# A change to a kernel

A Trainium2 kernel in raw Bass. Each change is traced through the code before it is run; then its result is given, and at the end why.

## The inputs

From the reference program:

~~~python
D_MODEL = 1024
BATCH = 1
SEQ = 256
DEPTH = 1
HEAD_DIM = 64
DIFF_WIDTH = D_MODEL // 2
DIFF_V_DIM = 2 * HEAD_DIM
N_DIFF_HEADS = DIFF_WIDTH // DIFF_V_DIM
MOBA_WIDTH = D_MODEL - DIFF_WIDTH
N_MOBA_HEADS = MOBA_WIDTH // HEAD_DIM
MIX_WIDTH = DIFF_WIDTH + MOBA_WIDTH
DQ_COLS = N_DIFF_HEADS * 2 * HEAD_DIM
DK_COLS = N_DIFF_HEADS * 2 * HEAD_DIM
DV_COLS = N_DIFF_HEADS * DIFF_V_DIM
MQ_COLS = N_MOBA_HEADS * HEAD_DIM
MK_COLS = N_MOBA_HEADS * HEAD_DIM
MV_COLS = N_MOBA_HEADS * HEAD_DIM
IN_WIDTH = DQ_COLS + DK_COLS + DV_COLS + MQ_COLS + MK_COLS + MV_COLS
Q_BLOCK = 128
MOBA_Q_BLOCK = 64
MOBA_BLOCK = 256
MOBA_TOPK = 3
N_BUCKETS = 32
MAX_DISTANCE = 128
N_BIAS_HEADS = N_DIFF_HEADS + N_MOBA_HEADS
N_GROUPS = 4
EXPERTS_PER_GROUP = 8
N_EXPERTS = N_GROUPS * EXPERTS_PER_GROUP
EXPERT_TOPK = 2
EXPERT_FF = D_MODEL // 2
EPS = 1e-6
NEG = -1e30
kernel_name = "hymba_diff_moba_hmoe_block"
_drawn_inputs = setup_inputs
def setup_inputs(seed: int = 0) -> dict:
    key = jax.random.key(seed)
    ks = jax.random.split(key, 24)
    f32 = jnp.float32
    nrm = lambda k, shape, s: jax.random.normal(k, shape, f32) * s
    gain = lambda k, shape: 1.0 + 0.05 * jax.random.normal(k, shape, f32)
    d = D_MODEL
    return {
        "x": nrm(ks[0], (BATCH, SEQ, d), 1.0),
        "c": nrm(ks[1], (BATCH, d), 1.0),
        "w_ada": nrm(ks[2], (DEPTH, d, 6 * d), 0.5 * d ** -0.5),
        "b_ada": nrm(ks[3], (DEPTH, 6 * d), 0.01),
        "pre_mix_gain": gain(ks[4], (DEPTH, d)),
        "post_mix_gain": gain(ks[5], (DEPTH, d)),
        "pre_ffn_gain": gain(ks[6], (DEPTH, d)),
        "post_ffn_gain": gain(ks[7], (DEPTH, d)),
        "w_in": nrm(ks[8], (DEPTH, d, IN_WIDTH), d ** -0.5),
        "lambda_q1": nrm(ks[9], (DEPTH, HEAD_DIM), 0.1),
        "lambda_k1": nrm(ks[10], (DEPTH, HEAD_DIM), 0.1),
        "lambda_q2": nrm(ks[11], (DEPTH, HEAD_DIM), 0.1),
        "lambda_k2": nrm(ks[12], (DEPTH, HEAD_DIM), 0.1),
        "diff_head_gain": gain(ks[13], (DEPTH, DIFF_V_DIM)),
        "w_out": nrm(ks[14], (DEPTH, MIX_WIDTH, d), MIX_WIDTH ** -0.5),
        "rel_bias": nrm(ks[15], (N_BUCKETS, N_BIAS_HEADS), 0.5),
        "w_group": nrm(ks[16], (DEPTH, d, N_GROUPS), d ** -0.5),
        "b_group": nrm(ks[17], (DEPTH, N_GROUPS), 0.01),
        "w_expert": nrm(ks[18], (DEPTH, d, N_EXPERTS), d ** -0.5),
        "b_expert": nrm(ks[19], (DEPTH, N_EXPERTS), 0.01),
        "w_gate": nrm(ks[20], (DEPTH, N_EXPERTS, d, EXPERT_FF), d ** -0.5),
        "w_up": nrm(ks[21], (DEPTH, N_EXPERTS, d, EXPERT_FF), d ** -0.5),
        "w_down": nrm(ks[22], (DEPTH, N_EXPERTS, EXPERT_FF, d), EXPERT_FF ** -0.5),
    }
def setup_inputs(seed=0):
    import zlib
    import numpy as np
    out = dict(_drawn_inputs(seed))
    spreads = {}
    factors = {'post_ffn_gain': 4.15,
     'lambda_q1': 8.0,
     'lambda_k1': 2.767,
     'b_group': 3.262,
     'b_expert': 2.959}
    for name, (base, spread) in spreads.items():
        noise = np.random.default_rng([zlib.crc32(name.encode()), seed]).standard_normal(out[name].shape)
        drawn = base * np.exp(spread * noise) if base else spread * noise
        out[name] = jnp.asarray(drawn.astype(out[name].dtype))
    for name, factor in factors.items():
        out[name] = (out[name] * factor).astype(out[name].dtype)
    return out
~~~

## The kernel

This version passes the check below. Parts that the changes do not touch are left out, as marked.

~~~python
import math
from contextlib import ExitStack
import concourse.bass as bass
from concourse import mybir
P = 128
SEQ, D = 256, 1024
TT = SEQ // P
DC = D // P
HEAD = 64
N_DIFF, N_MOBA = 4, 8
N_BIAS = N_DIFF + N_MOBA
PAIRS = N_DIFF + N_MOBA // 2
N_BUCKETS, MAX_DISTANCE = 32, 128
N_GROUPS, PER_GROUP = 4, 8
N_EXPERTS = N_GROUPS * PER_GROUP
FF = D // 2
FC = FF // P
EPS, NEG = 1e-6, -1e30
LAMBDA_INIT = 0.8 - 0.6 * math.exp(-0.3 * 0)
UW = 2048
RING = 12
AHEAD = 2
IN_FLIGHT = 3
HALF = 512
UPE = 6
UPT = 2 * UPE
SLOTS = 64
PASSES = SEQ // SLOTS
TURNS = N_EXPERTS // 2
# ... lines 30 to 35 stand in the diff
    units = halves[0] + halves[1]
    ada2 = [("ada", a, k) for a in (1, 2) for k in range(DC)]
    between = (3, 2, 3, 8)
    for b in range(2, 6):
        units += [("win", b, 0), ("win", b, 1)]
        units += ada2[:between[b - 2]]
        ada2 = ada2[between[b - 2]:]
    return units + [("wout", u, 0) for u in (2, 3, 0, 1)]
UNITS = prologue_units()
BASE = len(UNITS)
UNIT_AT = {u: n for n, u in enumerate(UNITS)}
ADA_ORDER = [u for u in UNITS if u[0] == "ada"]
def slot_of(n):
    return n % RING
def uses_of(n):
    return n // RING + 1
def buckets():
# ... lines 53 to 59 left out
    for d in range(SEQ):
# ... lines 61 to 65 left out
def build(nc, x, c, w_ada, b_ada, pre_mix_gain, post_mix_gain, pre_ffn_gain, post_ffn_gain, w_in,
# ... lines 67 to 71 left out
    with ctx:
        def sb(name, shape, dt=f32, at=ctx):
            return at.enter_context(nc.sbuf_tensor(name, shape, dt))
        def sem(name):
            return ctx.enter_context(nc.semaphore(name))
        W = [sb(f"W{slot}", [P, UW]) for slot in range(RING)]
        X = sb("X", [P, TT, D])
        Hn = sb("Hn", [P, TT, D])
        G2 = sb("G2", [P, D])
# ... lines 81 to 87 stand in the diff
        shcol = sb("shcol", [P, DC])
        cS = sb("cS", [P, DC])
        st = sb("st", [P, 64])
        epsb = sb("epsb", [P, 1])
        hgain = sb("hgain", [P, 1])
        wr = sb("wr", [P, DC, N_GROUPS + N_EXPERTS])
        brow = sb("brow", [1, N_GROUPS + N_EXPERTS])
# ... lines 95 to 107 left out
        m16 = sb("m16", [P, TT, N_EXPERTS], bf16)
        early = ExitStack()
        toe = sb("toe", [P, N_BIAS, SEQ], at=early)
        S = sb("S", [P, 2, 2, 3 * P], at=early)
        PT = sb("PT", [P, 2, 3 * P], at=early)
        tabT = sb("tabT", [N_BIAS, N_BUCKETS], at=early)
        line = sb("line", [N_BIAS, 3 * P], at=early)
# ... lines 115 to 138 stand in the diff
        OUT = PS[:, 0:4, :].rearrange("p (t n) f -> p t (n f)", t=TT)
# ... lines 140 to 146 stand in the diff
        c_mm, gain_mm, gcol_ready, scale_mm, scale_ready, shift_mm, shift_ready, hT_act, hT_dve = (
            sem(n) for n in ("c_mm", "gain_mm", "gcol_ready", "scale_mm", "scale_ready", "shift_mm", "shift_ready", "hT_act", "hT_dve"))
        xT_mm = sem("xT_mm")
        x_in = [sem(f"x_in{t}") for t in range(TT)]
        c_in, ada_b_in, ada_b_rest, pre_gain_in, gain_in, tab_in, lam_in = (
            sem(n) for n in ("c_in", "ada_b_in", "ada_b_rest", "pre_gain_in", "gain_in", "tab_in", "lam_in"))
        router_in, hgain_in, line_out, toe_in = (sem(n) for n in ("router_in", "hgain_in", "line_out", "toe_in"))
        mod_zero, rest_zero, consts, table_set, pool_step = (sem(n) for n in ("mod_zero", "rest_zero", "consts", "table_set", "pool_step"))
        c_silu, mod_mm, mod_row = (sem(n) for n in ("c_silu", "mod_mm", "mod_row"))
        stat_sq, stat_std, stat_inv = sem("stat_sq"), sem("stat_std"), sem("stat_inv")
        h_ready, hT_mm, hT_ready = sem("h_ready"), sem("hT_mm"), sem("hT_ready")
        proj_ready, lam_sum, lam_exp, lam_ready = (sem(n) for n in ("proj_ready", "lam_sum", "lam_exp", "lam_ready"))
        score_mm, score_read, negmax, exp_ready, prob_ready = (sem(n) for n in ("score_mm", "score_read", "negmax", "exp_ready", "prob_ready"))
        pt_mm, pt_ready, pv_mm, y_ready = (sem(n) for n in ("pt_mm", "pt_ready", "pv_mm", "y_ready"))
        sq_mm, rms_ready, inv_rms, diag_ready, rms_mm, ydiff_ready = (
            sem(n) for n in ("sq_mm", "rms_ready", "inv_rms", "diag_ready", "rms_mm", "ydiff_ready"))
        out_mm, x2_ready, logit_mm, dve_step = (sem(n) for n in ("out_mm", "x2_ready", "logit_mm", "dve_step"))
        group_sub, group_exp, pair_sub, pair_exp = (sem(n) for n in ("group_sub", "group_exp", "pair_sub", "pair_exp"))
        gate_turned = sem("gate_turned")
        out_half, y_sq, y_sum, h_half = sem("out_half"), sem("y_sq"), sem("y_sum"), sem("h_half")
        first_onehot, gates_ready, pg_filled = (sem(n) for n in ("first_onehot", "gates_ready", "pg_filled"))
        routed, pos_mm, placed = (sem(n) for n in ("routed", "pos_mm", "placed"))
        unit_used = [sem("even_used"), sem("odd_used")]
        onehot_ready, prep_mm, gather_mm, scatT_ready, xt_act, xt_dve = (
            sem(n) for n in ("onehot_ready", "prep_mm", "gather_mm", "scatT_ready", "xt_act", "xt_dve"))
        gu_read, gt_mm, silu_ready, hid_ready = (sem(n) for n in ("gu_read", "gt_mm", "silu_ready", "hid_ready"))
        zero_ready, part_ready, rest_ready, h3_ready = (
            sem(n) for n in ("zero_ready", "part_ready", "rest_ready", "h3_ready"))
        yh_ready, yl_ready, scat_mm = sem("yh_ready"), sem("yl_ready"), sem("scat_mm")
        gu_half, yh_half, yl_half = sem("gu_half"), sem("yh_half"), sem("yl_half")
        down_half = [sem("even_down_half"), sem("odd_down_half")]
        cur_ready, pass_shift, final_row, stored = sem("cur_ready"), sem("pass_shift"), sem("final_row"), sem("stored")
        final_scaled = sem("final_scaled")
        gained, warm = sem("gained"), sem("warm")
# ... lines 181 to 189 left out
        def by_twos(eng, two):
            two(0)
            with eng.Fori(1, LAST_TWO) as i:
                two(i)
            two(LAST_TWO)
        def spread_columns(v):
            return v.rearrange("p e (t o) -> p t e o", o=1).to_broadcast([P, TT, 2, SLOTS])
        def most_tokens(eng):
            eng.wait_ge(placed, 1)
            return eng.value_load(maxcnt[0:1, 0:1], min_val=0, max_val=SEQ)
        def more_passes(eng, most, one_pass, p=1):
            with eng.If(most > SLOTS * p):
# ... lines 202 to 207 left out
        def turns_before(i, odd, p):
            return i * 2 + (odd + TURNS * p)
        def units_before(i, odd, p, u):
            return i * (2 * UPE) + (UPE * odd + u + TURNS * UPE * p)
        def turn_in_pass(i, odd):
            return odd if isinstance(i, int) and i == 0 else 2
        def is_last(i, odd):
            return isinstance(i, int) and i == LAST_TWO and odd == 1
# ... lines 216 to 229 stand in the diff
            eng.wait_ge(unit_used[1], units)
        def unit_source(e, u):
            if u < 4:
                w = (w_gate, w_up)[u // 2]
                v = w.rearrange("l e (h p k) f -> h (l e) p (k f)", p=P, h=2)[u % 2]
            else:
                v = w_down.rearrange("l e (h p k) f -> h (l e) p (k f)", p=P, h=2)[u - 4]
            return v[bass.ds(e, 1)].rearrange("a p f -> (a p) f")
        @block.sync
        def _(sp):
            def load(n, source):
                k = source.shape[1]
                sp.dma_start(W[slot_of(n)][:].rearrange("p (k f) -> p k f", k=k), source).then_inc(unit_in[slot_of(n)], 16)
            def wait_reader(n):
                kind, a, b = UNITS[n]
                if kind == "first":
                    sp.wait_ge(first_used, FIRST_DONE[a, b])
                    if a == 1:
                        sp.wait_ge(scale_mm, b // 2 + 1)
                elif kind == "ada":
                    sp.wait_ge(ada_used, ADA_ORDER.index(UNITS[n]) + 1)
                elif kind == "win":
                    sp.wait_ge(win_used, 2 * (a + 1))
                else:
                    sp.wait_ge(out_mm, TT)
            for n, (kind, a, b) in enumerate(UNITS):
                if n >= RING:
                    wait_reader(n - RING)
                    sp.wait_ge(unit_in[slot_of(n - IN_FLIGHT)], 16 * uses_of(n - IN_FLIGHT))
                elif n >= AHEAD:
                    sp.wait_ge(unit_in[n - AHEAD], 16)
                if kind == "first":
                    at = a * D + b // 2 * HALF
                    rows = w_ada[0].rearrange("(k p) n -> p k n", p=P)[:, 4 * (b % 2):4 * (b % 2) + 4, at:at + HALF]
                    for pair, landed in ((0, first_in[n]), (1, unit_in[n])):
                        sp.dma_start(W[n][:, 2 * pair * HALF:2 * (pair + 1) * HALF].rearrange("p (k f) -> p k f", k=2),
                                     rows[:, 2 * pair:2 * pair + 2, :]).then_inc(landed, 16)
                elif kind == "ada":
                    load(n, w_ada[0, b * P:(b + 1) * P, a * UW:(a + 1) * UW].rearrange("p (k f) -> p k f", k=1))
                elif kind == "win":
# ... lines 270 to 272 left out
            def fetch(v, e, into, landed):
                sp.dma_start(into[:], unit_source(e, v // 2)).then_inc(landed, 16)
            def stream(p):
                first = TURNS * UPE * p
                for v in range(UPT):
                    if p == 0 and v in SPARES:
                        sp.wait_ge(pt_mm, PAIRS)
                        if v > SPARES[1]:
                            sp.wait_ge(pv_mm, PAIRS)
                            sp.wait_ge(gained, 2)
                        fetch(v, v % 2, V[SPARES.index(v)], spare_in[v])
                        continue
                    if p == 0:
                        wait_reader(BASE + v - RING)
                    else:
                        sp.wait_ge(unit_used[v % 2], first - UPE + v // 2 + 1)
                    fetch(v, v % 2, W[slot_of(BASE + v)], unit_in[slot_of(BASE + v)])
                if p == 0:
# ... lines 291 to 301 stand in the diff
            stream(0)
            more_passes(sp, most_tokens(sp), stream)
            out_v = out[0].rearrange("(t p) d -> p t d", p=P)
            for part in range(2 * TT):
                t, cols = part // 2, slice(part % 2 * 512, part % 2 * 512 + 512)
                sp.wait_ge(final_row, part + 1)
                sp.dma_start(out_v[:, t, cols], Hn[:, t, cols]).then_inc(stored, 16)
            sp.wait_ge(stored, 16 * 2 * TT)
        @block.gpsimd
        def _(pool):
            def on_all(row, n):
                return bass.AP(row.tensor, row.offset, [[0, P], [1, n]])
            nc.gpsimd.memset(ones[:], 1.0).then_inc(pool_step, 1)
            nc.gpsimd.memset(epsb[:], EPS).then_inc(consts, 1)
            pool.wait_ge(pool_step, 1)
            nc.gpsimd.affine_select(out=ident[:], in_=ones[:], compare_op=ALU.is_equal, fill=0.0, base=0,
# ... lines 318 to 324 stand in the diff
            nc.gpsimd.memset(S[:, 0, 0, 0:2 * P], 0.0).then_inc(bank_zero, 1)
            nc.gpsimd.memset(MOD[:, 2 * D:], 0.0).then_inc(rest_zero, 1)
            nc.gpsimd.memset(line[:], NEG).then_inc(pool_step, 1)
            pool.wait_ge(pool_step, 2)
            pool.wait_ge(tab_in, 16)
            spread = buckets()
            for lo, hi, b in spread:
                nc.gpsimd.tensor_scalar(line[:, P - 1 + lo:P + hi], ones[0:N_BIAS, 0:1].to_broadcast([N_BIAS, hi - lo + 1]),
# ... lines 333 to 336 left out
            pool.wait_ge(unit_in[slot_of(UNIT_AT["win", 2, 1])], 16 * uses_of(UNIT_AT["win", 2, 1]))
            pool.dma_start(toe[:], bass.AP(line_dram.tensor, 0, [[1, P], [3 * P, N_BIAS], [1, SEQ]])).then_inc(toe_in, 16)
            pool.wait_ge(unit_in[slot_of(UNIT_AT["win", 5, 1])], 16 * uses_of(UNIT_AT["win", 5, 1]))
            with nc.allow_non_contiguous_dma(reason="router columns"):
                pool.dma_start(gain[:, 1, :], on_all(post_mix_gain, D)).then_inc(gain_in, 16)
                pool.dma_start(gain[:, 2, :], on_all(pre_ffn_gain, D)).then_inc(gain_in, 16)
                pool.dma_start(G2[:], on_all(post_ffn_gain, D)).then_inc(gain_in, 16)
# ... lines 344 to 348 left out
            nc.gpsimd.tensor_copy(ident16[:], ident[:]).then_inc(consts, 1)
# ... lines 350 to 356 left out
            nc.gpsimd.tensor_tensor(diag, ident[:].rearrange("p (o q) -> p o q", o=1).to_broadcast([P, n, P]),
                                    st[:, 56:56 + n].rearrange("p (n o) -> p n o", o=1).to_broadcast([P, n, P]),
# ... lines 359 to 361 left out
            nc.gpsimd.tensor_tensor(MOD[:, 2 * D:3 * D], MOD[:, 2 * D:3 * D], gain[:, 1, :], ALU.mult).then_inc(gained, 1)
            pool.wait_ge(mod_row, 3)
            nc.gpsimd.tensor_tensor(MOD[:, 4 * D:5 * D], MOD[:, 4 * D:5 * D], gain[:, 2, :], ALU.mult).then_inc(gained, 1)
            pool.wait_ge(mod_row, 4)
            nc.gpsimd.tensor_tensor(G2[:], G2[:], MOD[:, 5 * D:], ALU.mult).then_inc(gained, 1)
            def column(turn, buf):
                nc.gpsimd.tensor_copy(cur[:, buf, :, :], PG[:, bass.ds(turn * 2, 2), 0, :]).then_inc(cur_ready, 1)
            def prepare(turn, buf, m, n):
                pool.wait_ge(cur_ready, m)
                if not isinstance(n, int) or n:
                    pool.wait_ge(onehot_ready, n * ONEHOTS)
                if not (isinstance(turn, int) and turn == TURNS - 1):
# ... lines 374 to 380 stand in the diff
                at = TURNS * p
                if p == 0:
                    pool.wait_ge(placed, 1)
                    nc.gpsimd.tensor_copy(cur[:, 1, :, :], PG[:, 2:4, 0, :]).then_inc(cur_ready, 2)
                    pool.wait_ge(gates_ready, 1)
                    nc.gpsimd.tensor_copy(cur16[:, 0, :, :, :], PG[:, 0:2, 1:4, :]).then_inc(onehot_ready, ONEHOTS)
                else:
                    pool.wait_ge(pass_shift, p)
                    pool.wait_ge(prep_mm, TURNS * p)
                    pool.wait_ge(cur_ready, at)
                    column(0, 0)
                    prepare(0, 0, at + 1, TURNS * p)
                prepare(1, 1, at + 2, TURNS * p + 1)
                with pool.Fori(1, LAST_TWO) as i:
                    for odd in (0, 1):
                        n = turns_before(i, odd, p)
                        pool.wait_ge(prep_mm, n - 1)
                        prepare(i * 2 + odd, odd, i * 2 + (odd + 1 + at), n)
                for odd in (0, 1):
                    n = turns_before(LAST_TWO, odd, p)
                    pool.wait_ge(prep_mm, n - 1)
                    prepare(2 * LAST_TWO + odd, odd, 2 * LAST_TWO + odd + 1 + at, n)
            all_passes(pool, one_pass)
        @block.scalar
        def _(act):
            def broadcast(row, n):
                return bass.AP(row.tensor, row.offset, [[0, P], [1, n]])
            with nc.allow_non_contiguous_dma(reason="small columns"):
                act.dma_start(cR, c.rearrange("b (k p) -> (b k) p", p=P)).then_inc(c_in, 16)
                act.dma_start(gainR, pre_mix_gain.rearrange("b (k p) -> (b k) p", p=P)).then_inc(pre_gain_in, 16)
                act.dma_start(scaleR, b_ada[:, D:2 * D].rearrange("b (k p) -> (b k) p", p=P)).then_inc(ada_b_in, 16)
                act.dma_start(shiftR, b_ada[:, 0:D].rearrange("b (k p) -> (b k) p", p=P)).then_inc(ada_b_in, 16)
# ... lines 413 to 418 left out
                act.dma_start(MOD[0:1, 2 * D:], b_ada[:, 2 * D:]).then_inc(ada_b_rest, 16)
                act.wait_ge(gain_mm, 1)
                nc.scalar.copy(gcols[:], PS[:, 1, 0:DC]).then_inc(gcol_ready, 1)
            def root_mean(n, source, squares):
                nc.scalar.activation(squares, source, ACT.Square, accum_out=st[:, n:n + 1]).then_inc(stat_sq, 1)
                act.wait_ge(stat_sq, n + 1)
                nc.scalar.activation(st[:, n:n + 1], st[:, n:n + 1], ACT.Sqrt, bias=epsb[:], scale=1.0 / D).then_inc(stat_std, 1)
            act.wait_ge(consts, 1)
            nc.scalar.activation(st[:, 14:15], epsb[:], ACT.Sqrt).then_inc(warm, 1)
            for t in range(TT):
                act.wait_ge(x_in[t], 16)
                root_mean(t, X[:, t, :], Hn[:, t, :])
            for t in range(TT):
                act.wait_ge(stat_inv, t + 1)
                nc.scalar.mul(Hn[:, t, :], X[:, t, :], st[:, 48 + t:49 + t]).then_inc(h_ready, 1)
            act.wait_ge(xT_mm, 2 * TT)
            for half in range(2):
# ... lines 436 to 439 left out
                for k in (4 * half, 4 * half + 1):
                    nc.scalar.activation(hT[:, k, :], PS[:, 4 + k // 2, (k % 2) * SEQ:(k % 2 + 1) * SEQ], ACT.Identity,
                                         bias=shcol[:, k:k + 1], scale=scol[:, k:k + 1]).then_inc(hT_act, 1)
            def projection(half):
# ... lines 444 to 446 left out
                if b in (2, 5):
                    nc.scalar.copy(Hn[:, h, (b // 3) * 512:(b // 3) * 512 + 512], bank).then_inc(proj_ready, 1)
                else:
                    chunk = {0: 0, 1: 4, 3: 8, 4: 12}[b] + 2 * h
                    bank = bank.rearrange("p (s t) -> p s t", t=SEQ)
# ... lines 452 to 467 left out
            def outputs(g):
                act.wait_ge(pv_mm, g + 1)
                y = PS[:, value_bank(g), 0:SEQ]
                nc.scalar.copy(qkT[:, output_chunk(g), :], y).then_inc(y_ready, 1)
                if g < N_DIFF:
                    nc.scalar.activation(sq[:, g * SEQ:(g + 1) * SEQ], y, ACT.Square).then_inc(y_ready, 1)
# ... lines 474 to 498 left out
            def mod_row_copy(part):
                act.wait_ge(mod_mm, part - 1)
                into = MOD[:, part * D:(part + 1) * D]
# ... lines 502 to 526 left out
            def first_part(t):
                act.wait_ge(h_ready, 3 + t)
                nc.scalar.copy(H3[:, 0, t, :], Hn[:, t, :]).then_inc(part_ready, 1)
            def half_square(n, source, half):
                cols = slice(half * FF, half * FF + FF)
                nc.scalar.activation(sq[:, cols], source[:, cols], ACT.Square, accum_out=st[:, 16 + n:17 + n]).then_inc(stat_sq if half else y_sq, 1)
            def half_root(n, count):
                act.wait_ge(y_sum, count)
                nc.scalar.activation(st[:, n:n + 1], st[:, n:n + 1], ACT.Sqrt, bias=epsb[:], scale=1.0 / D).then_inc(stat_std, 1)
# ... lines 536 to 555 left out
            for t in range(TT):
                act.wait_ge(rest_ready, t + 1)
                nc.scalar.copy(H3[:, 1, t, :], Hn[:, t, :]).then_inc(part_ready, 1)
# ... lines 559 to 564 left out
            def one_pass(p):
                if p:
                    act.wait_ge(scat_mm, TURNS * p)
                def output_high(buf, units):
                    both_used(act, units)
                    nc.scalar.mul(YH[:], PS[:, 2:4, :].rearrange("p b f -> p (b f)"),
                                  gcol[:, buf:buf + 1]).then_inc(yh_ready, 1)
# ... lines 572 to 574 left out
                def gate_half(n):
                    both_used(act, n * UPE + 2)
                    nc.scalar.copy(GU[:, 0:FF], PS[:, 0, :]).then_inc(gu_half, 1)
                def up_half(n):
                    both_used(act, n * UPE + 4)
                    nc.scalar.copy(GU[:, FF:2 * FF], PS[:, 1, :]).then_inc(gu_read, 1)
                def last_output(half, units):
# ... lines 582 to 586 left out
                    nc.scalar.mul(YH[:, half * FF:(half + 1) * FF], PS[:, 2 + half, :], gcol[:, 1:2]).then_inc(yh_ready if half else yh_half, 1)
# ... lines 588 to 590 left out
                def slots(n, buf, used, bank=0):
# ... lines 592 to 594 left out
                    nc.scalar.copy(ST[:, buf, :], PS[:, bank, :].bitcast(bf16)[:, 0:SEQ]).then_inc(scatT_ready, 1)
                    for which in (0, 1):
                        rows = slice(which * SLOTS, (which + 1) * SLOTS)
                        nc.scalar.copy(gcol[rows, buf:buf + 1], PS[rows, bank, SEQ + which:SEQ + which + 1]).then_inc(scatT_ready, 1)
# ... lines 599 to 624 left out
            act.wait_ge(scat_mm, TURNS)
# ... lines 626 to 629 left out
        def _(dve):
# ... lines 631 to 635 left out
            def ada(n):
                _, a, k = ADA_ORDER[n]
                at = UNIT_AT[ADA_ORDER[n]]
                dve.wait_ge(unit_in[slot_of(at)], 16 * uses_of(at))
# ... lines 640 to 645 left out
            def first(part, k, half, begin=0, end=HALF):
                at = UNIT_AT["first", part, 2 * half + k // 4]
                dve.wait_ge((unit_in if k % 4 > 1 else first_in)[at], 16)
# ... lines 649 to 698 left out
            def scores(g):
# ... lines 700 to 703 left out
                for t, cols, j in ((0, slice(0, P), slice(P - 1, None, -1)), (1, slice(P, 3 * P), slice(2 * P - 1, None, -1))):
                    if g < N_DIFF:
                        bias = toe[:, g:g + 1, j].to_broadcast([P, 2, cols.stop - cols.start])
# ... lines 707 to 714 left out
            def probabilities(g):
# ... lines 716 to 722 left out
                for t, cols in ((0, slice(0, P)), (1, slice(P, 3 * P))):
                    for m in range(2):
# ... lines 725 to 731 left out
                        elif m == 1:
# ... lines 733 to 752 left out
            dve.wait_ge(gained, 3)
            dve.wait_ge(stat_sq, 3)
            link(nc.vector.tensor_tensor(Hn[:, 0, :], OUT[:, 0, :], MOD[:, 2 * D:3 * D], ALU.mult))
            inverse(2)
            dve.wait_ge(stat_inv, 3)
            nc.vector.scalar_tensor_tensor(X[:, 0, :], Hn[:, 0, :], st[:, 50:51], X[:, 0, :], ALU.mult, ALU.add).then_inc(x2_ready, 1)
            dve.wait_ge(x2_ready, 1)
            link(nc.vector.tensor_tensor(Hn[:, 0, :], X[:, 0, :], MOD[:, 4 * D:5 * D], ALU.mult))
            inverse(3)
            dve.wait_ge(stat_inv, 4)
            nc.vector.scalar_tensor_tensor(Hn[:, 0, :], Hn[:, 0, :], st[:, 51:52], MOD[:, 3 * D:4 * D],
                                           ALU.mult, ALU.add).then_inc(h_ready, 1)
            def row_half(half):
                return slice(half * FF, half * FF + FF)
# ... lines 767 to 771 left out
            def scaled_out(half):
                dve.wait_ge(stat_sq if half else y_sq, 5 if half else 1)
                cols = row_half(half)
                return nc.vector.tensor_tensor(Hn[:, 1, cols], OUT[:, 1, cols], MOD[:, 2 * D + half * FF:2 * D + half * FF + FF], ALU.mult)
# ... lines 776 to 780 left out
            for half in range(2):
                cols = row_half(half)
                nc.vector.scalar_tensor_tensor(X[:, 1, cols], Hn[:, 1, cols], st[:, 52:53], X[:, 1, cols],
                                               ALU.mult, ALU.add).then_inc(x2_ready, 1)
            for half in range(2):
                cols = row_half(half)
                dve.wait_ge(x2_ready, 2 + half)
                link(nc.vector.tensor_tensor(Hn[:, 1, cols], X[:, 1, cols], MOD[:, 4 * D + half * FF:4 * D + half * FF + FF], ALU.mult))
# ... lines 789 to 791 left out
            for half in range(2):
                cols = row_half(half)
                nc.vector.scalar_tensor_tensor(Hn[:, 1, cols], Hn[:, 1, cols], st[:, 53:54], MOD[:, 3 * D + half * FF:3 * D + half * FF + FF],
                                               ALU.mult, ALU.add).then_inc(h_ready if half else h_half, 1)
            for t in range(TT):
                dve.wait_ge(hT_mm, 2 * (t + 1))
                dve.wait_ge(part_ready, t + 1)
                nc.vector.tensor_tensor(Hn[:, t, :], Hn[:, t, :], H3[:, 0, t, :], ALU.subtract).then_inc(rest_ready, 1)
            nc.vector.memset(GU[:, 0:256], 0.0).then_inc(zero_ready, 1)
            def last_part(t):
                dve.wait_ge(part_ready, TT + t + 1)
                nc.vector.tensor_tensor(H3[:, 2, t, :], Hn[:, t, :], H3[:, 1, t, :], ALU.subtract).then_inc(h3_ready, 1)
# ... lines 804 to 809 left out
            def spread(v, n):
                return v.rearrange("p (t o) -> p t o", o=1).to_broadcast([P, TT, n])
# ... lines 812 to 825 left out
            link(nc.vector.tensor_tensor(R[4].rearrange("p t (g j) -> p t g j", g=N_GROUPS),
                                         E.rearrange("p t (g j) -> p t g j", g=N_GROUPS),
                                         g4(3).rearrange("p t (g o) -> p t g o", o=1).to_broadcast([P, TT, N_GROUPS, PER_GROUP]),
# ... lines 829 to 833 left out
            nc.vector.tensor_tensor(d, m2, m1, ALU.subtract).then_inc(pair_sub, 1)
            o2 = first_of(R[7], m2, 8, N_EXPERTS)
            nc.vector.tensor_tensor(m16[:], o1, o2, ALU.add).then_inc(routed, 1)
            dve.wait_ge(pg_filled, 1)
            dve.wait_ge(routed, 1)
            dve.wait_ge(pos_mm, 1)
            place = PS[:, 1, 0:TT * N_EXPERTS].rearrange("p (t n) -> p t n", t=TT)
# ... lines 841 to 847 stand in the diff
                dve.wait_ge(group_exp, 1)
                link(nc.vector.tensor_reduce(gw, g4(0), AX.X, ALU.add))
                link(nc.vector.reciprocal(gw, gw))
                dve.wait_ge(pair_exp, 1)
                link(nc.vector.tensor_scalar(t1, d, 1.0, None, ALU.add))
                link(nc.vector.reciprocal(t1, t1))
                link(nc.vector.tensor_tensor(t1, t1, gw, ALU.mult))
# ... lines 855 to 865 left out
            def one_pass(p):
                if p:
                    dve.wait_ge(scat_mm, TURNS * p)
                    dve.wait_ge(onehot_ready, ONEHOTS * TURNS * p)
                    nc.vector.tensor_scalar(PG[:, :, 0, :], PG[:, :, 0, :], -float(SLOTS), None, ALU.add).then_inc(pass_shift, 1)
                def output_low(buf, done):
                    dve.wait_ge(yh_ready, done)
                    nc.vector.scalar_tensor_tensor(YL[:], PS[:, 2:4, :].rearrange("p b f -> p (b f)"), gcol[:, buf:buf + 1],
                                                   YH[:].bitcast(f32), ALU.mult, ALU.subtract).then_inc(yl_ready, 1)
                def last_output(half, done):
                    cols = slice(half * FF, (half + 1) * FF)
# ... lines 877 to 882 left out
                def tokens(n, begun):
                    if begun:
                        both_used(dve, n * UPE - 2)
# ... lines 886 to 892 left out
                def two(i):
                    for odd in (0, 1):
# ... lines 895 to 899 left out
                        elif not p:
# ... lines 901 to 906 left out
                last_output(0, TURNS * (p + 1))
                last_output(1, TURNS * (p + 1))
                if p:
                    dve.wait_ge(scat_mm, TURNS * (p + 1))
# ... lines 911 to 913 left out
            dve.wait_ge(scat_mm, TURNS)
            nc.vector.tensor_tensor(Hn[:, 1, :], ACC[:, 1, :], G2[:], ALU.mult).then_inc(final_scaled, 1)
            dve.wait_ge(stat_sq, 7)
            link(nc.vector.tensor_tensor(Hn[:, 0, :], ACC[:, 0, :], G2[:], ALU.mult))
            dve.wait_ge(final_scaled, 1)
            for t in range(TT):
                inverse(6 + t)
                dve.wait_ge(stat_inv, 7 + t)
                for half in range(2):
                    cols = slice(half * 512, half * 512 + 512)
                    nc.vector.scalar_tensor_tensor(Hn[:, t, cols], Hn[:, t, cols], st[:, 54 + t:55 + t], X[:, t, cols],
                                                   ALU.mult, ALU.add).then_inc(final_row, 1)
        @block.tensor
        def _(pe):
            def arrived(unit):
                at = UNIT_AT[unit]
                pe.wait_ge(unit_in[slot_of(at)], 16 * uses_of(at))
# ... lines 931 to 935 left out
            def mod_parts(a):
                return [MOD[:, a * D + 512 * b:a * D + 512 * b + 512] for b in range(2)]
            def column(out, rows, gate):
                pe.wait_ge(gate, 16)
                return nc.tensor.matmul(out, rows, ident[0:DC, 0:DC], start=True, stop=True)
            column(PS[:, 0, 0:DC], cR, c_in).then_inc(c_mm, 1)
            column(PS[:, 1, 0:DC], gainR, pre_gain_in).then_inc(gain_mm, 1)
            def transpose_h(t, before_h, bank):
                pe.wait_ge(h_ready, before_h + t + 1)
                for half in range(2):
                    for k in range(4):
                        last = nc.tensor.transpose(PS[:, bank + 2 * t + half, k * P:(k + 1) * P],
                                                   Hn[:, t, (4 * half + k) * P:(4 * half + k + 1) * P], ident[:])
                    last.then_inc(hT_mm, 1)
            def add_rows(out, part, k):
                return nc.tensor.matmul(out, MOD[:, part * D + k * P:part * D + (k + 1) * P], ones[:, 0:1],
                                        start=False, stop=True, skip_group_check=True)
            def scale_columns(half):
                if half == 0:
                    pe.wait_ge(ada_b_in, 32)
                nc.tensor.matmul(PS[:, 2, 0:4], scaleR, ident[0:DC, 4 * half:4 * half + 4], start=True, stop=True)
                if half == 0:
                    pe.wait_ge(c_silu, 1)
                    for k in ON_TENSOR:
                        at = UNIT_AT["first", 1, k // 4]
                        pe.wait_ge(unit_in[at], 16)
                        for col in range(4):
                            nc.tensor.matmul(PS[:, 2, col:col + 1], W[at][:, k % 4 * HALF + col * P:k % 4 * HALF + (col + 1) * P], cS[:, k:k + 1],
# ... lines 964 to 968 left out
            def shift_columns(half):
                pe.wait_ge(scale_ready, half + 1)
                for chunk in range(2):
                    at = 4 * half + 2 * chunk
                    nc.tensor.matmul(PS[:, 3 - chunk, 0:2], shiftR, ident[0:DC, at:at + 2], start=True, stop=True)
# ... lines 974 to 981 left out
            def half_projection(b, upper, slices):
                arrived(("win", b, upper))
                w = W[slot_of(UNIT_AT["win", b, upper])]
                for s in slices:
                    for k in range(4 * upper, 4 * upper + 4):
# ... lines 987 to 989 left out
                        last = nc.tensor.matmul(PS[:, projection_bank(b, s // 2), (s % 2) * SEQ:(s % 2 + 1) * SEQ], w[:, c0:c0 + P], hT[:, k, :],
# ... lines 991 to 994 left out
            for t in range(TT):
                pe.wait_ge(h_ready, t + 1)
                for half in range(2):
                    for k in range(4 * half, 4 * half + 4):
                        last = nc.tensor.transpose(PS[:, 4 + k // 2, (k % 2) * SEQ + t * P:(k % 2) * SEQ + (t + 1) * P],
# ... lines 1000 to 1067 left out
            def weigh_values(g):
# ... lines 1069 to 1076 left out
                if g < N_DIFF:
                    jobs = [(0, slice(0, P), Hn[:, 0, g * P:(g + 1) * P], Hn[:, 1, g * P:(g + 1) * P])]
                else:
                    jobs = []
                    for m in range(2):
                        c0 = 512 + (2 * (g - N_DIFF) + m) * HEAD
                        jobs.append((m, slice(64 * m, 64 * m + 64), Hn[:, 0, c0:c0 + HEAD], Hn[:, 1, c0:c0 + HEAD]))
                for m, rows, v0, v1 in jobs:
                    nc.tensor.matmul(PS[rows, bank, 0:SEQ], v0, PT[:, m, 0:SEQ], start=True, stop=False)
                    last = nc.tensor.matmul(PS[rows, bank, P:SEQ], v1, PT[:, m, SEQ:3 * P], start=False, stop=True)
# ... lines 1087 to 1126 left out
            def project_out(t, rows, begin, end):
                for k in rows:
                    arrived(("wout", k // 2, 0))
                    for half in range(2):
                        wo = W[slot_of(UNIT_AT["wout", k // 2, 0])][:, (k % 2) * D + half * 512:(k % 2) * D + half * 512 + 512]
# ... lines 1132 to 1162 left out
            for half in range(2):
                for k in range(4):
                    arrived(("wout", k // 2, 0))
                    wo = W[slot_of(UNIT_AT["wout", k // 2, 0])][:, (k % 2) * D + half * 512:(k % 2) * D + half * 512 + 512]
                    last = nc.tensor.matmul(PS[:, 2 + half, :], qkT[:, output_chunk(k), P:2 * P], wo, start=False, stop=(k == 3))
                last.then_inc(out_mm if half else out_half, 1)
            def turn_over(n, bank):
                for i in range(n):
                    nc.tensor.matmul(PS[:, bank, 0:P], ident[:], ident[:], start=True, stop=True)
            pe.wait_ge(router_in, 64)
            for t in range(TT):
                if t:
                    turn_over(4, 7)
                    for half, ready, count in ((0, h_half, 1), (1, h_ready, 4)):
                        pe.wait_ge(ready, count)
                        for k in range(4):
                            last = nc.tensor.transpose(PS[:, 6 + half, k * P:(k + 1) * P],
                                                       Hn[:, 1, (4 * half + k) * P:(4 * half + k + 1) * P], ident[:])
# ... lines 1181 to 1201 left out
            for b in range(4):
                nc.tensor.matmul(PS[:, 4 + b, :], ident16[:], GU[:, 0:256].bitcast(bf16), start=True, stop=True)
            turn_over(2, 3)
            pe.wait_ge(h3_ready, TT)
            def one_pass(p):
                def gather(n, buf, turn):
# ... lines 1208 to 1215 left out
                    for k in range(DC):
                        first = k // 4 * FF + k % 4
                        for t in range(TT):
                            for part in range(3):
                                last = nc.tensor.matmul(PS[:, 2 + k // 4, k % 4 * P:(k % 4 + 1) * P], H3[:, part, t, first:first + FF - 3:4],
                                                        OH[:, buf, t, :], start=(t == 0 and part == 0),
                                                        stop=(t == TT - 1 and part == 2))
                        if k % 4 == 3:
                            last.then_inc(gather_mm, 1)
# ... lines 1225 to 1232 stand in the diff
                    turn_over_half(0, gate_turned)
                def transpose_up(n):
                    pe.wait_ge(gu_read, n + 1)
                    turn_over_half(1, gt_mm)
                def prepare(n, buf, bank=0):
                    if bank == 0:
                        pe.wait_ge(silu_ready, n)
                    pe.wait_ge(onehot_ready, (n + 1) * ONEHOTS)
                    for t in range(TT):
                        nc.tensor.transpose(PS[:, bank, :].bitcast(bf16)[:, t * P:(t + 1) * P], OH[:, buf, t, :], ident16[:])
                    for t in range(TT):
                        for part in range(3):
                            last = nc.tensor.matmul(PS[:, bank, SEQ:SEQ + 2], OH[:, buf, t, :], cur16[:, buf, :, part, t],
                                                    start=(t == 0 and part == 0), stop=(t == TT - 1 and part == 2))
                    last.then_inc(prep_mm, 1)
                def scatter(n, buf):
                    for y, ready in ((YH, yh_ready), (YL, yl_ready)):
                        pe.wait_ge(ready, n + 1)
                        for t in range(TT):
                            for half in range(2):
                                last = nc.tensor.matmul(PS[:, 4 + 2 * t + half, :], ST[:, buf, t * P:(t + 1) * P],
# ... lines 1254 to 1256 left out
                def halves_of(which):
                    return slice(which * SLOTS, (which + 1) * SLOTS)
                def gate_up(n, i, odd):
# ... lines 1260 to 1263 left out
                    for u in range(4):
# ... lines 1265 to 1270 left out
                        for which in (0, 1):
                            unit_arrived(pe, i, odd, unit_of(u, which), p)
                        for q in range(4):
                            k = 4 * (u % 2) + q
                            for which in (0, 1):
                                rows = halves_of(which)
                                last = nc.tensor.matmul(PS[rows, u // 2, :], XT[:, k, rows],
                                                        unit_at(i, odd, unit_of(u, which), p)[:, q * FF:(q + 1) * FF],
                                                        start=(k == 0), stop=(k == DC - 1))
                                if q == 3:
                                    last.then_inc(unit_used[which], 1)
                def down(n, i, odd):
                    pe.wait_ge(hid_ready, n + 1)
                    for u in (4, 5):
                        for which in (0, 1):
                            unit_arrived(pe, i, odd, unit_of(u, which), p)
                        for q in range(4):
                            k = 2 * (u - 4) + q // 2
                            for which in (0, 1):
                                rows = halves_of(which)
                                last = nc.tensor.matmul(PS[rows, 2 + q % 2, :], HT[:, k, rows],
                                                        unit_at(i, odd, unit_of(u, which), p)[:, q * FF:(q + 1) * FF],
                                                        start=(k == 0), stop=(k == FC - 1))
                                if q == 3:
                                    last.then_inc(unit_used[which], 1)
                def last_down(n):
                    pe.wait_ge(hid_ready, n + 1)
                    for u in (4, 5):
                        for which in (0, 1):
                            unit_arrived(pe, LAST_TWO, 1, unit_of(u, which), p)
                        for q in ((0, 1, 2, 3) if u == 4 else (0, 2, 1, 3)):
                            k = 2 * (u - 4) + q // 2
                            for which in (0, 1):
                                rows = halves_of(which)
                                last = nc.tensor.matmul(PS[rows, 2 + q % 2, :], HT[:, k, rows],
                                                        unit_at(LAST_TWO, 1, unit_of(u, which), p)[:, q * FF:(q + 1) * FF],
                                                        start=(k == 0), stop=(k == FC - 1))
                                if q == 3:
                                    last.then_inc(unit_used[which], 1)
                                elif u == 5 and q == 2:
                                    last.then_inc(down_half[which], 1)
                def last_scatter(n):
                    for half in range(2):
                        for y, ready, part in ((YH, yh_ready, yh_half), (YL, yl_ready, yl_half)):
# ... lines 1315 to 1318 left out
                            for t in range(TT):
                                last = nc.tensor.matmul(PS[:, 4 + 2 * t + half, :], ST[:, 1, t * P:(t + 1) * P],
                                                        y[:, half * FF:(half + 1) * FF],
# ... lines 1322 to 1343 left out
                end = TURNS * (p + 1)
# ... lines 1345 to 1368 left out
~~~

## The check

Each version is built for the chip and then run in the instruction-level simulator with its race detector on. The run must end, and the outputs must be finite and agree with the reference within bounds. A version can fail by a data race, a semaphore race, a deadlock, NaN or inf, wrong values, a read of memory that it has not written, or a refusal by the build. The simulator fills memory that was never written with NaN and refuses most reads of bytes that still belong to an earlier tile.

## Change 1, to the kernel above

~~~diff
--- before.py
+++ after.py
@@ -30,6 +30,7 @@
 LAST_TWO = TURNS // 2 - 1
 ONEHOTS = 2 * TT + 1
 SPARES = (8, 9, 10, 11)
+AHEAD_SPARES = (0, 1, 2)
 def prologue_units():
     halves = [[("first", part, 2 * half + j) for part in (1, 0) for j in range(2)]
               + [("win", b, half) for b in range(2)] for half in range(2)]
@@ -81,7 +82,7 @@
         ident = sb("ident", [P, P])
         ones = sb("ones", [P, P])
         ident16 = sb("ident16", [P, P], bf16)
-        slot_no = sb("slot_no", [P, 2 * TT * SLOTS])
+        slot_no = sb("slot_no", [P, SLOTS])
         num32 = sb("num32", [P, TT, N_EXPERTS])
         gcols = sb("gcols", [P, DC])
         scol = sb("scol", [P, DC])
@@ -115,24 +116,25 @@
         gain = sb("gain", [P, 3, D], at=early)
         before = gain[:, 0, 0:P]
         qkT = sb("qkT", [P, 16, SEQ], at=early)
+        MOD = sb("MOD", [P, 6 * D], at=early)
         hT = sb("hT", [P, DC, SEQ], at=early)
-        MOD = sb("MOD", [P, 6 * D], at=early)
         cR, gainR = PT[0:DC, 1, 0:P], PT[0:DC, 1, P:2 * P]
         scaleR, shiftR = PT[0:DC, 1, 2 * P:3 * P], PT[0:DC, 0, 2 * P:3 * P]
         lams = PT[:, 0, 0:4 * HEAD].rearrange("p (n d) -> p n d", n=4)
         early.close()
         sq = MOD[:, 0:D]
         diag = MOD[:, D:2 * D].rearrange("p (n q) -> p n q", n=N_DIFF * TT)
-        V = [sb(f"V{n}", [P, UW]) for n in range(len(SPARES))]
+        V = [sb(f"V{n}", [P, UW]) for n in range(len(SPARES) + 1)]
         H3 = sb("H3", [P, 3, TT, D], bf16)
-        GU = sb("GU", [P, 2 * FF])
         XT = sb("XT", [P, DC, 2 * SLOTS])
         SG = sb("SG", [P, FC, 2 * SLOTS])
         HT = sb("HT", [P, FC, 2 * SLOTS])
+        ST = sb("ST", [P, 2, SEQ], f32r)
+        OH = sb("OH", [P, 2, TT, 2 * SLOTS], bf16)
+        V += [sb("V5", [P, UW]), Hn[:].rearrange("p t d -> p (t d)")]
+        GU = sb("GU", [P, 2 * FF])
         YH = sb("YH", [P, D], f32r)
         YL = sb("YL", [P, D], f32r)
-        OH = sb("OH", [P, 2, TT, 2 * SLOTS], bf16)
-        ST = sb("ST", [P, 2, SEQ], f32r)
         gcol = sb("gcol", [P, 2])
         junk = W[0][:, 0:D]
         PS = ctx.enter_context(nc.psum_tensor("PS", [P, 8, 512], f32))
@@ -140,7 +142,7 @@
         ACC = PS[:, 4:8, :].rearrange("p (t n) f -> p t (n f)", t=TT)
         line_dram = nc.dram_tensor("line_dram", [N_BIAS, 3 * P], f32).ap()
         unit_in = [sem(f"unit_in{s}") for s in range(RING)]
-        spare_in = {u: sem(f"spare_in{u}") for u in SPARES}
+        spare_in = {u: sem(f"spare_in{u}") for u in SPARES + AHEAD_SPARES}
         ada_used, first_used, win_used = sem("ada_used"), sem("first_used"), sem("win_used")
         first_in = {n: sem(f"first_in{n}") for n, unit in enumerate(UNITS) if unit[0] == "first"}
         bank_zero = sem("bank_zero")
@@ -216,14 +218,15 @@
         def unit_of(u, which):
             return 2 * u + which
         def is_spare(i, odd, v, p):
-            return p == 0 and isinstance(i, int) and i == 0 and odd == 0 and v in SPARES
+            return p == 0 and isinstance(i, int) and i == 0 and v in (AHEAD_SPARES if odd else SPARES)
         def unit_at(i, odd, v, p):
-            return V[SPARES.index(v)] if is_spare(i, odd, v, p) else W[slot_of(BASE + v)]
+            return V[(SPARES + AHEAD_SPARES).index(v)] if is_spare(i, odd, v, p) else W[slot_of(BASE + v)]
         def unit_arrived(eng, i, odd, v, p):
             if is_spare(i, odd, v, p):
                 eng.wait_ge(spare_in[v], 16)
                 return
-            fills = uses_of(BASE + v) + odd + TURNS * p - (v in SPARES)
+            first = isinstance(i, int) and i == 0 and odd == 0 and p == 0
+            fills = uses_of(BASE + v) + odd + TURNS * p - (v in SPARES or (v in AHEAD_SPARES and not first))
             eng.wait_ge(unit_in[slot_of(BASE + v)], i * 32 + 16 * fills)
         def both_used(eng, units):
             eng.wait_ge(unit_used[0], units)
@@ -291,11 +294,26 @@
                     for v in SPARES:
                         wait_reader(BASE + v - RING)
                         fetch(v, 2 + v % 2, W[slot_of(BASE + v)], unit_in[slot_of(BASE + v)])
+                    for v in AHEAD_SPARES:
+                        if v == 0:
+                            sp.wait_ge(gained, 2)
+                        elif v == 1:
+                            sp.wait_ge(h_ready, 2 + TT)
+                        else:
+                            sp.wait_ge(h3_ready, TT)
+                        fetch(v, 2 + v % 2, V[len(SPARES) + v], spare_in[v])
+                    for v in AHEAD_SPARES:
+                        sp.wait_ge(unit_used[v % 2], v // 2 + 1)
+                        fetch(v, 4 + v % 2, W[slot_of(BASE + v)], unit_in[slot_of(BASE + v)])
                     for v in range(UPT):
-                        if v not in SPARES:
+                        if v not in SPARES + AHEAD_SPARES:
                             sp.wait_ge(unit_used[v % 2], v // 2 + 1)
                             fetch(v, 2 + v % 2, W[slot_of(BASE + v)], unit_in[slot_of(BASE + v)])
-                with sp.Fori(2 if p == 0 else 1, TURNS) as i:
+                    for v in range(UPT):
+                        if v not in AHEAD_SPARES:
+                            sp.wait_ge(unit_used[v % 2], UPE + v // 2 + 1)
+                            fetch(v, 4 + v % 2, W[slot_of(BASE + v)], unit_in[slot_of(BASE + v)])
+                with sp.Fori(3 if p == 0 else 1, TURNS) as i:
                     for v in range(UPT):
                         sp.wait_ge(unit_used[v % 2], i * UPE + (first + v // 2 + 1 - UPE))
                         fetch(v, i * 2 + v % 2, W[slot_of(BASE + v)], unit_in[slot_of(BASE + v)])
@@ -318,7 +336,7 @@
                                     pattern=[[-1, P]], channel_multiplier=1).then_inc(consts, 1)
             nc.gpsimd.affine_select(out=before, in_=ones[:], compare_op=ALU.is_gt, fill=0.0, base=0,
                                     pattern=[[1, P]], channel_multiplier=-1).then_inc(consts, 1)
-            nc.gpsimd.iota(slot_no[:], pattern=[[0, 2 * TT], [1, SLOTS]], base=0, channel_multiplier=0,
+            nc.gpsimd.iota(slot_no[:], pattern=[[1, SLOTS]], base=0, channel_multiplier=0,
                            allow_small_or_imprecise_dtypes=True).then_inc(consts, 1)
             nc.gpsimd.iota(num32[:], pattern=[[0, TT], [1, N_EXPERTS]], base=-64, channel_multiplier=0,
                            allow_small_or_imprecise_dtypes=True).then_inc(consts, 1)
@@ -374,7 +392,7 @@
                     column(turn + 1, 1 - buf)
                 for t in range(TT):
                     for which in (0, 1):
-                        nc.gpsimd.tensor_scalar(OH[:, buf, t, which * SLOTS:(which + 1) * SLOTS], slot_no[:, 0:SLOTS],
+                        nc.gpsimd.tensor_scalar(OH[:, buf, t, which * SLOTS:(which + 1) * SLOTS], slot_no[:],
                                                 cur[:, buf, which, t:t + 1], None, ALU.is_equal).then_inc(onehot_ready, 1)
                 nc.gpsimd.tensor_copy(cur16[:, buf, :, :, :], PG[:, bass.ds(turn * 2, 2), 1:4, :]).then_inc(onehot_ready, 1)
             def one_pass(p):
@@ -841,7 +859,7 @@
             link(nc.vector.scalar_tensor_tensor(R[1], place, 1.0, m16[:], ALU.add, ALU.mult))
             link(nc.vector.tensor_scalar(posm[:, :, 0:N_EXPERTS], R[1], -1.0, None, ALU.add))
             nc.vector.tensor_tensor(OH[:, 0, :, :].rearrange("p t (e s) -> p t e s", e=2),
-                                    slot_no[:].rearrange("p (t e s) -> p t e s", t=TT, e=2),
+                                    slot_no[:].rearrange("p (t e s) -> p t e s", t=1, e=1).to_broadcast([P, TT, 2, SLOTS]),
                                     spread_columns(PG[:, 0:2, 0, :]), ALU.is_equal).then_inc(first_onehot, 1)
             nc.vector.tensor_reduce(maxcnt[:], PS[0:1, 1, 64:64 + N_EXPERTS], AX.X, ALU.max).then_inc(placed, 1)
             def gate_parts():
@@ -1225,8 +1243,7 @@
                 def turn_over_half(up, done):
                     for k in range(FC):
                         first = up * FF + k // 2 * 2 * P + k % 2
-                        last = nc.tensor.matmul(PS[:, up, k * P:(k + 1) * P], GU[:, first:first + 2 * P - 1:2], ident[:],
-                                                start=True, stop=True)
+                        last = nc.tensor.transpose(PS[:, up, k * P:(k + 1) * P], GU[:, first:first + 2 * P - 1:2], ident[:])
                     last.then_inc(done, 1)
                 def transpose_gate(n):
                     pe.wait_ge(gu_half, n + 1)
~~~

### Trace

1. The hunks in order.
 - `AHEAD_SPARES = (0, 1, 2)` is new.
 - `slot_no` shrinks from 256 to 64 floats.
 - `MOD` and `hT` swap places in the early region.
 - `V` gains `V4`, `V5` and a flat view of `Hn`. `GU`, `ST`, `OH`, `YH`, `YL` and others move.
 - `spare_in` gains keys 0, 1 and 2.
 - `is_spare`, `unit_at` and `fills` learn about turn 1.
 - `stream(0)` fetches turn-1 units 0..2 ahead, then turn 2 by hand, and its loop begins at 3.
 - The iota, the Pool compare and the Vector one-hot follow the new `slot_no`.
 - `turn_over_half` uses a transpose.

2. Addresses relative to the early region, in bytes.
 - Early tiles: toe 0–12288, S –18432, PT –21504, tabT –21632, line –23168, gain –35456, qkT –51840, MOD –76416, hT –84608.
 - MOD parts are 4096 each: part 0 at 51840, part 2 at 60032, part 3 at 64128, part 4 at 68224, part 5 at 72320.
 - Late tiles: V0..V4 0–40960, H3 –53248, XT –57344, SG –59392, HT –61440, ST –63488, OH –64512, V5 –72704, GU –76800, YH –80896, YL –84992, gcol –85000.
 - The old peak was 84608, so the region grows by 392. `slot_no` gives back 768, so the total falls.

3. `V4` (32768–40960) lies on the tail of `gain[:, 2]` and on qkT chunks 0..5. Could PE still read qkT? Before this fetch, the loop over `SPARES` runs `wait_reader(BASE + v - RING)`. Those are the four wout units, so `sp.wait_ge(out_mm, TT)` holds and projection is over. The gain part is read by the second `gained` instruction, and `sp.wait_ge(gained, 2)` stands in front. Both sides are covered.

4. `V5` (64512–72704) lies on MOD parts 3, 4 and the head of 5. The wait is `h_ready, 2 + TT`, that is 4. ScalarE supplies 1 and 2. VectorE supplies 3 with row 0 and 4 with the second half of row 1, which is the last reader of part 3. Part 4 is read earlier, by the products that lead to that instruction. Part 5 is read by the Pool product into `G2`. SP waits only for `gained` 2, but VectorE passed `dve.wait_ge(gained, 3)` before h_ready 3, so that read is ordered transitively.

5. The third spare is `Hn` itself, 2 × 1024 floats = UW. Its last printed readers are the PE transposes (`hT_mm`, awaited before the subtraction), the ScalarE copies (`part_ready`) and `last_part`, which reads `Hn[:, t, :]` and raises `h3_ready`. `sp.wait_ge(h3_ready, TT)` needs both rows. Afterwards VectorE writes `Hn[:, 1, :]` only behind `dve.wait_ge(scat_mm, TURNS)`, by which time PE has consumed turn 1. The homes of `R` and `E` are in omitted lines; nothing printed places them in `Hn`.

6. H3 moves onto qkT chunks 5 and up, and its last piece reaches into `sq`. `H3[:, 0, 0, :]` is 40960–43008, touching chunks 5, 6 and 7. It is written behind h_ready 3, which does not itself require the row-1 projection. Are those chunks read by that projection? `chunk = {0: 0, 1: 4, 3: 8, 4: 12}[b] + 2 * h` makes 4..7 the diff keys. The projection reads `output_chunk(k)`, whose body is omitted, as is ScalarE's order of the row-1 squares against `first_part(0)`. If outputs reuse query chunks, or if the squares come first, it is safe. The printed lines show no conflict, but this stays open.

7. The other H3 pieces. `H3[:, 0, 1, :]` waits for h_ready 4, which follows stat_sq 5 and hence the row-1 output. `H3[:, 1, …]` follows `hT_mm`, and PE does those transposes after projecting. `H3[:, 2, 1, :]` at 51200–53248 covers part of `sq`; it follows `part_ready` 4, and the row-1 squares precede h_ready 4 through the inverses.

8. Other moved tiles.
 - XT, SG and HT sit on sq, diag and MOD part 2; they are written only after gathers or later, behind routing.
 - OH's first writers follow routing (VectorE) or `pool.wait_ge(placed, 1)`, after the last reads of MOD parts 2 and 3.
 - The `GU[:, 0:256]` memset covers 72704–73728, MOD part 5, whose reader is behind `gained` 3.
 - YH and YL lie on hT, which is consumed by projection and possibly by the logits; their writes come after expert matmuls.

9. Fill counts for v in 0..2, with u = `uses_of(BASE + v)`. Turn 0: `first` is true, fills = u. Turn 1: spare, waits `spare_in[v]`. Turn 2 (i=1, odd=0): 32 + 16(u−1) = 16(u+1); the slot has had turn 0 and turn 2, so it matches. Turn 15: 224 + 16(u+1−1) = 16(u+14), matching fourteen further fills. Pass 1, turn 0: u+15, the next fill. For v = 8, turn 1: u+1−1 = u, its first routed fill into W. For v = 3, turn 1: u+1. All equal what the stream issues.

10. Slot reuse in `stream(0)`. Turn-2 unit 0 overwrites its W after `unit_used[0] >= 1`, and unit 2 after `>= 2`: turn 0's uses. Units 3..7 fetch turn 1 after turn 0's use. Units 3..11 then fetch turn 2 after `UPE + v // 2 + 1`, turn 1's use. The loop at i=3 waits `18 + v//2 + 1 − 6`, turn 2's use, and i=15 waits for turn 14. Experts are 2, 4 and `i * 2`, plus v % 2: right. No slot semaphore has two fills in flight. Can SP's new waits hang? `gained`, `h_ready` and `h3_ready` depend only on loads issued before, and turn 0 already has all its units, so no cycle appears.

11. The index into `V`: `(SPARES + AHEAD_SPARES).index(v)` gives 4, 5, 6 for 0, 1, 2, and the fetch uses `V[len(SPARES) + v]`, the same. Tensor names V0..V4 and V5 are distinct. `into[:]` on the Hn view is a [128, 2048] pattern.

12. One-hot: a [P, 1, 1, 64] view broadcast to [P, 2, 2, 64] has steps 0, 0, 1; the other input already has three free dimensions. Values equal the old repeated iota. Pool reads 64 columns as before.

13. The transpose takes fp32 `GU` at step 2, an fp32 identity and an fp32 PSUM output. The Trainium skill's PSUM page says a transpose writes the input dtype uncast, and its two-slot pairing concerns 1- and 2-byte elements only. Later groups there open with `start`. Bits left by it therefore do no harm, and the values are exact.

14. Weighing: counts, slot reuse and the printed address overlaps all close. The riskiest printed new access is the `Hn` fetch, closed by `sp.wait_ge(h3_ready, TT)`. The residual doubt is `H3[:, 0, 0, :]` over qkT chunks 5..7, where the deciding lines are omitted; were it to fail, a data race would be the likeliest form. The forecast is a pass.

Verdict before the run: it passes the check (chance of passing: 77 in 100).

### Result

The version passed the check. It also gave the right result on a Trainium2 chip.

## Why change 1 passed

A near version failed with a data race:

~~~text
RaceCondition: Single-core race (core 0)
WRITE(H3) without proper synchronization with prior op READ(hT) which is PE instruction #394, but this WRITE is only synchronized with PE instructions through #392.
Prior Instruction I-3401 :  PE Matmult wait:S[hT_ready]>=4 out=[dt.float32@PS_set+36:[[4096, 128], [1, 36]]] in=[dt.float32@wr_set:[[288, 128], [1, 36]], dt.float32@hT_set+128:[[2048, 128], [1, 128]]] start_tensor_calc=True stop_tensor_calc=False tile_size=(128, 128) tile_position=(0, 0) 
[cut]
~~~

From that version to this one:

~~~diff
--- before.py
+++ after.py
@@ -117,6 +117,6 @@
         before = gain[:, 0, 0:P]
         qkT = sb("qkT", [P, 16, SEQ], at=early)
+        MOD = sb("MOD", [P, 6 * D], at=early)
         hT = sb("hT", [P, DC, SEQ], at=early)
-        MOD = sb("MOD", [P, 6 * D], at=early)
         cR, gainR = PT[0:DC, 1, 0:P], PT[0:DC, 1, P:2 * P]
         scaleR, shiftR = PT[0:DC, 1, 2 * P:3 * P], PT[0:DC, 0, 2 * P:3 * P]
@@ -132,6 +132,6 @@
         ST = sb("ST", [P, 2, SEQ], f32r)
         OH = sb("OH", [P, 2, TT, 2 * SLOTS], bf16)
+        V += [sb("V5", [P, UW]), Hn[:].rearrange("p t d -> p (t d)")]
         GU = sb("GU", [P, 2 * FF])
-        V += [sb("V5", [P, UW]), Hn[:].rearrange("p t d -> p (t d)")]
         YH = sb("YH", [P, D], f32r)
         YL = sb("YL", [P, D], f32r)
~~~

The easiest place to break was `hT`, which PE reads very late: the message shows a matmul of `wr` with `hT`, the router logits. Their order against early writers of the reused bytes decides the case.

In the near version `hT` stood before `MOD`, at 51840–60032 from the early region's start. `H3` at 40960–53248 covered its first 1408 bytes. `last_part(1)` writes `H3[:, 2, 1, :]` at 51200–53248 after `part_ready`. That chain reaches back to `hT_mm`, the transposes, and not to the logits. The message says so: the write is ordered through PE #392, the read is #394. The read `hT_set+128` falls at 52352–52864. The writer is likely `last_part(1)`, since the H3 instruction is cut off.

Here `MOD` comes first, so that tail of `H3` lies on `sq`, whose row-1 squares precede `h_ready` 4. `hT` moves to 76416–84608, under the end of `GU` (to 76800), `YH` and `YL`. The first write there in `up_half` waits `both_used(act, n * UPE + 4)`, expert matmuls that PE issues after the logits.

`V5` before `GU` matters too. In the other order it would end at 76800, over 384 bytes of `hT`, behind only `sp.wait_ge(h_ready, 2 + TT)` (not run). The rule comes from the message: a reused byte needs a wait that covers its last reader on another engine.

The trace in hindsight. The forecast was right. Steps 2, 7 and 8 decided it, by placing `H3` and the late tiles over `MOD` and `hT`. Step 8 left out that `GU` also covers 76416–76800 of `hT`; `both_used` in `up_half` closes that. Step 14 ranked the `Hn` fetch riskiest, while the near run points to `hT`.

Step 8's "possibly by the logits" is settled: the message shows the `wr` matmul reading `hT`. Step 6 rested on the omitted `output_chunk` and ScalarE order; the simulator pass reports no race on `H3[:, 0, 0, :]` there. Step 5's unprinted homes of `R` and `E` likewise caused no reported fault. Step 7's row-0 transposes rest partly on omitted lines.

To carry over. When tiles are reordered in a reused region, recompute the byte ranges and check each new writer's wait against the last reader of the old tile, including a late one such as the router matmul, and not only against the transposes before it.
